# A change to a kernel

A Trainium2 kernel in raw Bass. Each change is traced through the code before it is run; then its result is given, and at the end why.

## The inputs

From the reference program:

~~~python
D_MODEL = 1024
BATCH = 1
SEQ = 512
DEPTH = 1
N_HEADS_A = 8
HEAD_DIM_A = 64
N_IDX_HEADS = 16
IDX_DIM = 64
TOPK_MAX = 256
N_HEADS_B = 8
QK_NOPE_DIM = 64
QK_ROPE_DIM = 32
V_DIM_B = 64
Q_LORA = 384
KV_LORA = 256
D_MIX = N_HEADS_A * HEAD_DIM_A + N_HEADS_B * V_DIM_B
D_FF = 2816
ROPE_THETA = 10000.0
EPS = 1e-6
Q_BLOCK = 128
PROJ_SIZES = (
    N_HEADS_A * HEAD_DIM_A,
    HEAD_DIM_A,
    HEAD_DIM_A,
    N_IDX_HEADS * IDX_DIM,
    IDX_DIM,
    N_IDX_HEADS,
    Q_LORA,
    KV_LORA,
    QK_ROPE_DIM,
)
D_PROJ = sum(PROJ_SIZES)
CTX_LEN = 256
GRID_W = 64
D_CONV = 1024
CONV_W = 3
N_Q_HEADS = 8
N_KV_HEADS = 2
HEAD_DIM = 128
GROUP = N_Q_HEADS // N_KV_HEADS
N_MOD = 9
Q_W = N_Q_HEADS * HEAD_DIM
KV_W = N_KV_HEADS * HEAD_DIM
PIECE_WIDTHS = (D_CONV, D_CONV, D_CONV, Q_W, KV_W, KV_W, 2 * D_MODEL)
D_IN = int(sum(PIECE_WIDTHS))
SPLITS = tuple(int(s) for s in np.cumsum(PIECE_WIDTHS)[:-1])
_drawn_inputs = setup_inputs
def setup_inputs(seed=0):
    out = dict(first_inputs(seed))
    for name, value in second_inputs(seed + 1).items():
        if name != "x":
            out[name + "_2"] = value
    return out
def setup_inputs(seed=0):
    import zlib
    import numpy as np
    out = dict(_drawn_inputs(seed))
    spreads = {}
    factors = {'g_q_lat': 5.279,
     'g_kv_lat': 3.717,
     'ctx_2': 8.0,
     'c_ctx_2': 3.475,
     'b_mod_2': 2.702,
     'norm1_g_2': 3.57,
     'norm3_g_2': 3.589,
     'q_norm_g_2': 8.0,
     'k_norm_g_2': 8.0}
    for name, (base, spread) in spreads.items():
        noise = np.random.default_rng([zlib.crc32(name.encode()), seed]).standard_normal(out[name].shape)
        drawn = base * np.exp(spread * noise) if base else spread * noise
        out[name] = __import__('jax').numpy.asarray(drawn.astype(out[name].dtype))
    for name, factor in factors.items():
        out[name] = (out[name] * factor).astype(out[name].dtype)
    return out
~~~

## The kernel

This version passes the check below. Parts that the changes do not touch are left out, as marked.

~~~python
import concourse.bass as bass
from concourse import mybir
from contextlib import ExitStack
P = 128
F32 = mybir.dt.float32
F32R = mybir.dt.float32r
ACT = mybir.ActivationFunctionType
ALU = mybir.AluOpType
AX = mybir.AxisListType
ds = bass.ds
T, TC, D, DFF = 512, 256, 1024, 2816
KD = D // P
# ... lines 13 to 21 left out
IDX_HEADS, TOPK = 16, 128
# ... lines 23 to 25 left out
W_IN_TILES = ([("qi", j, 640 + j * P) for j in range(8)] + [("misc", 0, None), ("kv", 0, 512)]
# ... lines 27 to 37 left out
class Count:
    def __init__(self, sem):
        self.sem, self.n, self.turn = sem, 0, 0
    def inc(self, ins):
        self.n += 1
        return ins.then_inc(self.sem, 1)
    def settle(self, eng, ins):
        self.inc(ins)
        eng.wait_ge(self.sem, self.turn + self.n)
def build(nc, inp, out):
    ctx = ExitStack()
    with ctx:
        def sb(name, shape, dt=F32, st=ctx):
            return st.enter_context(nc.sbuf_tensor(name, shape, dt))
        def sem(name):
            return ctx.enter_context(nc.semaphore(name))
# ... lines 54 to 59 left out
        NLF = sb("NLF", [P, KD, T + TC], F32, nf)
        nf.close()
        NL = sb("NL", [P, KD, T + TC], F32R)
# ... lines 63 to 65 left out
        RAW = [sb(f"RAW{s}", [P, SLOT]) for s in range(2)]
# ... lines 67 to 69 left out
        WH = [sb(f"WH{s}", [P, SLOT], F32R) for s in range(2)]
        WL = [sb(f"WL{s}", [P, SLOT], F32R) for s in range(2)]
# ... lines 72 to 76 left out
        SAR, VAR = sb("SAR", [P, 2, T + TC], F32R, sr), sb("VAR", [P, 2, T + TC], F32R, sr)
        sr.close()
        SA = sb("SA", [P, 2, T + TC])
        VA = sb("VA", [P, 2, T + TC])
        RB = sb("RB", [P, T])
# ... lines 82 to 86 left out
        RT = sb("RT", [P, 3 * NT])
# ... lines 88 to 98 left out
        OUTB = sb("OUTB", [P, NT, D], F32, late)
        late.close()
        MW = [sb(f"MW{s}", [P, KD // 2, 2 * P], F32, ff) for s in range(2)]
# ... lines 102 to 115 left out
        VAP = sb("VAP", [P, NT, 2, P], F32, a1)
# ... lines 117 to 119 left out
        PERM = NLF[:, 0:2, T:T + TC].rearrange("p a (b c) -> p a b c", b=2)
        M8 = sb("M8", [P, 8], F32, a1)
        WI = sb("WI", [P, NT, IDX_HEADS], F32, a1)
# ... lines 123 to 149 left out
        B = [PS[:, i * 512:(i + 1) * 512] for i in range(8)]
        G, U, CG, CU = (B[0], B[2]), (B[1], B[3]), (B[4], B[6]), (B[5], B[7])
# ... lines 152 to 166 left out
        x_sq, x_rms = sem("x_sq"), sem("x_rms")
        first_loaded, first_hi, first_lo = sem("first_loaded"), sem("first_hi"), sem("first_lo")
        norm_lo2 = sem("norm_lo2")
# ... lines 170 to 176 stand in the diff
        ix_hi, ix_split = sem("ix_hi"), sem("ix_split")
        v_zero, v_mm, v_out = sem("v_zero"), sem("v_mm"), sem("v_out")
        pj_rope, pj_y, pj_cos, pj_sw, pj_rot = (sem(f"pj_{c}") for c in ("rope", "y", "cos", "sw", "rot"))
# ... lines 180 to 213 left out
        def loaded(b0, u, i=0):
            return i * 32 + 16 * sum(dmas[(b0 + u) % 2:b0 + u + 1:2])
# ... lines 216 to 232 left out
        MACC = RB[:, :].rearrange("p (v c) -> p v c", v=2)
        PAIR0 = {0: 0, 8: 4, 12: 6, 20: 10, 24: 12, 30: 15, 38: 19, 42: BOTH, 50: BOTH + 4, 54: BOTH + 6, 62: BOTH + 10,
                 66: BOTH + 12}
        assert M0["ffn3"] + NF + 8 == 2 * MOD_PAIRS
        def vectors(m0):
            return 2 if PAIR0[m0] < BOTH else 1
        def flipped(m0):
            return CXIN[:, 1:2, :] if m0 >= M0["ffn3"] else VA[:, :, T:T + TC]
# ... lines 241 to 264 left out
        def wait(eng, s, value):
            if value is not None:
                eng.wait_ge(s, value)
        VF, SF = VA[:, :, :].rearrange("p a t -> p (a t)"), SA[:, :, :].rearrange("p a t -> p (a t)")
        norms = []
        class Norm:
            def __init__(self, src, n, tok, gain, dst=None, shift=None, ready=None, early=False, rows=False):
                self.src, self.n, self.tok, self.gain, self.dst, self.shift = src, n, tok, gain, dst, shift
                self.ready = ready
                self.base, self.no = sum(m.n for m in norms if m.applied), sum(not m.rows for m in norms)
                self.rows, self.sq = rows, sum(m.n for m in norms if not m.rows)
# ... lines 276 to 278 left out
                self.lo, self.lo2 = sum(m.n - len(m.pooled) for m in norms if m.dst), sum(len(m.pooled) for m in norms)
                self.mm, self.acc = sum(m.sums for m in norms), sum(m.n - 2 for m in norms if m.early)
                self.low = sum(m.n for m in norms if m.dst)
                self.cols = tok // P
                self.dg = sum(m.cols for m in norms)
# ... lines 284 to 289 left out
        def scaled(m, k):
            return VF[:, (k % 3) * T:(k % 3 + 1) * T] if m.tok == T else VA[:, k % 2, T:T + TC]
# ... lines 292 to 297 left out
        def squares(m, k):
# ... lines 299 to 302 left out
            if m.tok < T:
                return SA[:, k % 2, T:T + TC]
            return VA[:, 0, 0:m.tok] if m.early and k == 0 else SA[:, k % 2, 0:m.tok]
        def x_src(k):
            return X[:, k, :]
        def n_dst(k):
            return NH[:, k, 0:T], NL[:, k, 0:T]
        def items_of(n):
            found = []
            for half, t in enumerate(W_IN_TILES[2 * n:2 * n + 2]):
                name, j = t[0], t[1]
                found += {"qi": [("rope", half, VA[:, half, 0:T])] if name == "qi" else None,
                          "qa": [("rope", half, QA[:, j, :])] if name == "qa" else None,
                          "misc": [("twice", half, VA[:, half, 0:T]), ("kr", half, None), ("wi", half, None)],
                          "kv": [("twice", half, KA[:, :]), ("va", half, None)], "lat": []}[name]
            return found
        ITEMS = [items_of(n) for n in range(10)]
        ITEM0 = [sum(len(x) for x in ITEMS[:n]) for n in range(11)]
# ... lines 321 to 329 stand in the diff
        NG = len(UNITS) // PER_GROUP
        def q_scores(u):
            kind, h, q = UNITS[u]
            keys = (q + 1) * P
            if kind == "b":
# ... lines 335 to 341 left out
        def qa_spare(j):
            return NL[64:128, 2 + 2 * (j % 2):4 + 2 * (j % 2), T:T + TC]
# ... lines 344 to 347 left out
        def pt_of(u):
            kind, h, q = UNITS[u]
            i = q if kind == "b" else h // 2
# ... lines 351 to 363 left out
        IX0 = {n: sum(2 * len(IN_W[m]) for m in IN_W if m < n) for n in range(6, 11)}
# ... lines 365 to 381 left out
        def low_of(j, q0, q1):
            if q0 == 1:
                return NL[:, 2 + j // 2, T + (j % 2) * P:T + (j % 2 + 1) * P]
# ... lines 385 to 396 left out
        def scaled_by(kind, u):
            return len([x for x in range(u + 1) if by_dve(x) == kind])
# ... lines 399 to 450 left out
        def modulated(which, src, tok, dst, ready, early=False, rows=False):
# ... lines 452 to 474 left out
        def q_bank(i):
            return (G, U)[i % 2][(q_b + i // 2) % 2]
# ... lines 477 to 495 left out
        def _(sp):
# ... lines 497 to 517 left out
            def gate_up(b0, n, wg, cg, wu, cu, m0=None):
                for b, j, s, _ in stage(sp, b0, n):
                    wait(sp, w_lo, after(b, -1))
# ... lines 521 to 525 left out
            def pairs(b0, n, w, k0, kn, c0, straight=False, m0=None):
                for b, j, s, _ in stage(sp, b0, n, straight):
                    if b0 == ba_b and j < 2:
                        sp.wait_ge(at2_s, 16 * (j + 1))
                    wait(sp, w_lo, after(b, -1))
# ... lines 531 to 536 left out
            def ffn(stages, wg, cg, wu, cu, wd, last=False, name=None):
                k0, m0 = 0, M0.get(name)
                for c, (kn, (bg, bd)) in enumerate(zip(CHUNKS, stages)):
                    gate_up(bg, kn, wg, cg + k0 * P, wu, cu + k0 * P, m0)
                    m1 = None if m0 is None else m0 + kn
                    m1 = None if last_mods(name, c) == 1 else m1
                    pairs(bd, KD // 2, wd, k0, kn, 0, last and c == 2, m1)
                    m0 = None if m1 is None or last_mods(name, c) == 2 else m1 + KD // 2
# ... lines 545 to 553 stand in the diff
                    for c0, width, at in (MISC if name == "misc" else ((c, P, 0),)):
                        sp.dma_start(raw[:, half, :, at:at + width],
                                     w_in[:, c0:c0 + width].rearrange("(k p) n -> p k n", p=P)).then_inc(w_loaded[s], 16)
                if n == 1:
                    sp.wait_ge(pe_done, w_in_b)
                    sp.wait_ge(mod_s, 8 * M0["ffn2"])
                    sp.dma_start(TA[:, :, :], inp["rope64"]).then_inc(a_loaded, 16)
                    for j in range(4):
                        sp.dma_start(TB[32 * j:32 * j + 32, :, :], inp["rope96"][64:96]).then_inc(a_loaded, 16)
# ... lines 563 to 568 stand in the diff
                             w_ukv[k * P:(k + 1) * P].rearrange("p (h c) -> p h c", h=HB)[:, :, 64:128])\
                    .then_inc(w_loaded[s], 16)
# ... lines 571 to 576 stand in the diff
                    for c0, c1, at in ((64, 96, 256), (0, 64, 0)):
                        sp.dma_start(RAW[s][:, k * 384 + at:k * 384 + at + 4 * (c1 - c0)]
                                     .rearrange("p (h c) -> p h c", h=4), rows[:, :, c0:c1]).then_inc(w_loaded[s], 16)
                for k in range(2):
# ... lines 581 to 622 left out
            def exchanged(done):
                for r in range(0, P, 32):
                    sp.dma_start(MX[r:r + 32, :, :], VA[r ^ 32:(r ^ 32) + 32, :, 0:T]).then_inc(done, 16)
# ... lines 626 to 645 left out
        def _(pe):
# ... lines 647 to 684 left out
            def norm_spread(m, banks_free):
                wait(pe, psum_free, banks_free)
# ... lines 687 to 698 left out
            def begin(b):
# ... lines 700 to 703 left out
                wait(pe, psum_free, after(b, -1))
            def tile(outs, wt, xs, kn, ready=None, m=None, between=None):
                for k in range(kn):
# ... lines 707 to 709 left out
                    if m is not None:
                        (o,), ((xh, xl),) = outs, xs
                        pe.wait_ge(norm_hi, m.low + k + 1)
# ... lines 713 to 725 left out
            def tiles(outs, wt, xs, kn, ready=None, m=None, within=None, halves=None, between=None):
# ... lines 727 to 729 left out
                for i, k in enumerate(ks):
# ... lines 731 to 736 left out
                    if m is not None:
                        pe.wait_ge(norm_hi, m.low + k + 1)
# ... lines 739 to 823 left out
            xb = [[[G[s][:, :]] for s in range(2)], [[U[s][:, :]] for s in range(2)]]
            xcb = [[[G[s][:, :], CG[s][:, 0:TC]] for s in range(2)], [[U[s][:, :], CU[s][:, 0:TC]] for s in range(2)]]
            XS = [part(NH, NL, 0, T)]
            XCS = XS + [part(NH, NL, T, T + TC)]
            HS = [part(HH, HL, 0, T)]
            HCS = HS + [part(HH, HL, T, T + TC)]
            def ffn(stages, m, h0, xs, hs, banks, last=False):
                for c, (kn, (bg, bd)) in enumerate(zip(CHUNKS, stages)):
# ... lines 832 to 841 left out
            x_spread(NT - 1)
            busy(8)
            ffn(ffn1, norm1, H0["ffn1"], XS, HS, xb)
            norm(norm_mix, w_in_b)
# ... lines 846 to 851 stand in the diff
                        pe.wait_ge(rope_out, i - 1)
                    o = B[4 + i % 2]
# ... lines 854 to 866 stand in the diff
                        p = {"twice": 2, "kr": 3}[kind]
                        last = pe.matmul(o[:, :], PERM[:, p // 2, p % 2, :], src, start=True, stop=True)
                    last.then_inc(rope_mm, 1)
            def values(t):
# ... lines 871 to 876 left out
                for k in range(2):
                    xh, xl = (z[:, (3, 7)[k], t * P:(t + 1) * P] for z in (NH, NL))
# ... lines 879 to 883 left out
            def index_pair(n):
                if n == 0:
                    pe.wait_ge(ix_split, 17)
                    pe.wait_ge(rope_out, ITEM0[5])
                if n == IX0[8] + 2:
                    pe.wait_ge(rope_out, ITEM0[10])
                if n == N1:
                    pe.wait_ge(psum_free, v_b)
                for i in (n, n + 1):
                    wait(pe, ix_relu, ix_bank_free(i))
# ... lines 894 to 902 left out
            for n in range(10):
# ... lines 904 to 920 left out
                if n == 0:
                    last = tiles(((G[s][:, :],), (U[s][:, :],)), wt, XS, KD, m=norm_mix)
                for half in range(len(W_IN_TILES[2 * n:2 * n + 2])) if n else ():
                    last = tile(((G, U)[half][s][:, :],), lambda k: wt(half, k), XS, KD, between=index_between(half))
# ... lines 925 to 931 stand in the diff
            def three(o, wh, wl, xh, xl, first, final):
                pe.matmul(o, wh, xh, start=first, stop=False)
                pe.matmul(o, wh, xl, start=False, stop=False)
                return pe.matmul(o, wl, xh, start=False, stop=final)
            def rope_product(n):
# ... lines 937 to 940 left out
                for k in range(3):
                    c = k * 384 + 256
                    wh, wl = (z[s][:, c:c + P] for z in (WH, WL))
                    last = three(B[6][:, :], wh, wl, NH[:, k, 0:T], NL[:, k, 0:T], k == 0, k == 2)
                last.then_inc(pj_rope, 1)
            def key_product(n, p):
# ... lines 947 to 949 left out
                elif n:
                    pe.wait_ge(pj_key_out, 2)
                elif p:
                    pe.wait_ge(ix_relu, len(INDEX))
                o = key_bank(n, p)
                for k in range(2):
                    c = 1152 + k * 256 + p * P
                    last = three(o[:, :], WH[s][:, c:c + P], WL[s][:, c:c + P],
                                 NH[:, (3, 7)[k], 0:T], NL[:, (3, 7)[k], 0:T], k == 0, k == 1)
                last.then_inc(pj_key, 1)
            def query_product(n, p):
# ... lines 961 to 963 left out
                elif n:
                    pe.wait_ge(pj_query_out, 4 * n - 2)
                for k in range(3):
                    c = k * 384 + p * P
                    wh, wl = (z[s][:, c:c + P] for z in (WH, WL))
                    last = three(B[5 + p][:, :], wh, wl, NH[:, k, 0:T], NL[:, k, 0:T], k == 0, k == 2)
# ... lines 970 to 1028 left out
            def values_step(j, t):
# ... lines 1030 to 1043 left out
                ins = pe.matmul(value_bank(g)[:, c0:T], v, pt_half(x)[:, t, c0:T], start=x == 0 and t == 0, stop=x == 1 and last)
                if last:
                    ins.then_inc(at_p, 1)
# ... lines 1047 to 1134 left out
            def key_sums():
                for i in range(2 * KVC):
# ... lines 1137 to 1142 left out
                    pe.matmul(o, ones[:, :], SA[:, h, at], start=True, stop=True).then_inc(hk_mm, 1)
# ... lines 1144 to 1246 left out
        def _(act):
            def split(s, at, b, cols=SLOT):
                act.wait_ge(w_loaded[1 - s], at)
                wait(act, pe_done, after(b, 0))
                act.activation(WH[1 - s][:, 0:cols], RAW[1 - s][:, 0:cols], ACT.Copy).then_inc(w_hi, 1)
# ... lines 1252 to 1274 left out
            def norm_high(m, k0=0, k1=None):
                if m.dst:
                    for k in range(k0, k1 or m.n):
# ... lines 1278 to 1281 left out
                        if m.shift:
                            ins = act.activation(m.dst(k)[0], scaled(m, k), ACT.Identity, bias=m.shift(k))
                        else:
                            ins = act.activation(m.dst(k)[0], scaled(m, k), ACT.Copy)
                        ins.then_inc(norm_hi, 1)
# ... lines 1287 to 1291 left out
            def ctx_work(j):
# ... lines 1293 to 1301 left out
                if 0 < j < 3:
                    for n in (2 * j - 2, 2 * j - 1):
                        act.wait_ge(ctx_tp, n + 1)
                        act.activation(CX[:, (n % 2) * 4:(n % 2) * 4 + 4, (n // 2) * P:(n // 2 + 1) * P],
                                       B[6 + n % 2][:, :].rearrange("p (f c) -> p f c", f=4), ACT.Copy).then_inc(ctx_out, 1)
            def gate_up(b0, n, tok, func=ACT.Silu, ahead=False, high=None):
                for b, j, s, at in stage(act, b0, n, high is not None, lead=2 if ahead else 0):
# ... lines 1309 to 1313 left out
                    wait(act, psum_free, after(b, -1))
                    if tok > T:
                        act.activation(SA[:, s, T:tok], CG[s][:, 0:tok - T], func)
                    act.activation(SA[:, s, 0:T], G[s][:, :], func).then_inc(gate_done, 1)
# ... lines 1318 to 1341 left out
            def out_copied(k):
                act.wait_ge(ot_done, k + 1)
                act.activation(OUTB[:, :, k * P:(k + 1) * P], B[4 + k % 3][:, :].rearrange("p (t c) -> p t c", t=NT),
                               ACT.Copy).then_inc(ot_out, 1)
            def ffn(stages, tok, m, ahead=True):
                for c, (kn, (bg, bd)) in enumerate(zip(CHUNKS, stages)):
                    ctx = m is norm_x1
                    gate_up(bg, kn, tok, ahead=ahead and c == 0, high=norm_c1 if ctx and c == 1 else None)
# ... lines 1350 to 1360 left out
            for h in range(2):
                act.wait_ge((first_loaded, w_loaded[0])[h], 16)
                ins = act.activation(WH[0][:, h * D:(h + 1) * D], RAW[0][:, h * D:(h + 1) * D], ACT.Copy)
                ins.then_inc((first_hi, w_hi)[h], 1)
            norm_high(norm1)
            act.wait_ge(v_loaded, 16)
            for v, name in enumerate(("c", "c_ctx")):
# ... lines 1368 to 1371 left out
            def index_relu(n):
                act.wait_ge(ix_mm, n + 1)
                wait(act, ix_acc, ix_slot_free(n))
                keys = (INDEX[n][0] + 1) * P
                act.activation(ix_relu_slot(n)[:, 0:keys], B[IX_BANK[n]][:, 0:keys], ACT.Relu).then_inc(ix_relu, 1)
            for n in range(10):
# ... lines 1378 to 1380 left out
                if n == 8:
                    act.activation(warm[:, :], eps[:, :], ACT.Sqrt)
                    act.wait_ge(rope_out, ITEM0[10])
                    norm_squares(norm_q, 0, 2)
                elif n == 9:
                    norm_squares(norm_q, 2, 3)
                for i in range(IX0.get(n, 0), IX0.get(n + 1, 0) if n in IN_W else 0):
                    index_relu(i)
                for i, half in enumerate(COPIED[n], COPY0[n]):
# ... lines 1390 to 1399 stand in the diff
            norm_squares(norm_kv, 1, 2)
            norm_high(norm_q, 0, 2)
            norm_root(norm_kv)
            norm_high(norm_q, 2, 3)
            def rope_copied(n):
# ... lines 1405 to 1407 left out
                act.activation(rope_y_of(n), B[6][:, :], ACT.Copy).then_inc(pj_y, 1)
            for n in range(N1, len(INDEX)):
# ... lines 1410 to 1413 left out
                for t in range(NT):
                    if n == VALUES_AT[t]:
# ... lines 1416 to 1420 left out
                        act.activation(o[:, :, 0, 0:64], v[:, :, 0, :], ACT.Copy)
                        act.activation(o[:, :, 1, 64:128], v[:, :, 1, :], ACT.Copy).then_inc(v_out, 1)
# ... lines 1423 to 1425 left out
            def queries_copied(n, p):
                act.wait_ge(pj_query, 2 * n + p + 1)
                for i in (2 * p, 2 * p + 1):
                    if n:
                        act.wait_ge(at_s, 4 * i + 4)
                    act.activation(QB[half_rows(i), i, :], B[5 + p][half_rows(i), :], ACT.Copy).then_inc(pj_query_out, 1)
# ... lines 1432 to 1439 left out
            def normalised(u):
# ... lines 1441 to 1443 left out
                act.activation(p, p, ACT.Copy, scale=stat(DEN, u)).then_inc(at_r, 1)
            def turned(u):
# ... lines 1446 to 1450 left out
                act.activation(pt_of(u), B[2 + u % 2][:, 0:keys].rearrange("p (s q) -> p s q", q=P), ACT.Copy)\
                    .then_inc(at_c, 1)
            def heads(g):
# ... lines 1454 to 1456 left out
                act.activation(o, i, ACT.Copy).then_inc(at_h, 1)
# ... lines 1458 to 1489 left out
            act.activation(RB[:, :], B[4][:, :], ACT.Copy).then_inc(f_rb, 1)
# ... lines 1491 to 1513 left out
            for h in range(KVC):
                act.activation(SA[:, h, 0:T], KXB[h], ACT.Square).then_inc(hk_sq, 1)
            for h in range(KVC):
                act.activation(SA[:, h, T:T + TC], KCB[h], ACT.Square).then_inc(hk_sq, 1)
            def q_high(i):
                act.wait_ge(hn_out, i + 1)
                act.activation(two(QT[:, i, :]), q_full(i), ACT.Copy).then_inc(hn_hi, 1)
            for b in range(q_b, v2_b):
# ... lines 1522 to 1531 left out
                for i in (2 * (b - q_b), 2 * (b - q_b) + 1):
                    if i >= 2:
                        act.wait_ge(hn_mm, i - 1)
                    act.activation(SA[:, i % 2, 0:T], q_bank(i), ACT.Square).then_inc(hn_sq, 1)
            def k_high(h):
                act.wait_ge(hk_out, h + 1)
                act.activation(KT[:, h, :], KTF[:, h, :], ACT.Copy).then_inc(hk_hi, 1)
# ... lines 1539 to 1553 left out
            def turned2(u):
                n = u // 4
                for x in range(2):
# ... lines 1557 to 1559 left out
                    act.activation(pt2_of(n, x, u % 4),
                                   B[4 + x][:, 0:3 * P].rearrange("p (t q) -> p t q", q=P),
                                   ACT.Copy).then_inc(at2_c, 1)
            def heads2(n):
                act.wait_ge(at2_v, n + 1)
                g, q = n // NT, n % NT
                act.activation(NH[:, g * 4:g * 4 + 4, q * P:(q + 1) * P],
                               o_bank(n)[:, :].rearrange("p (h q) -> p h q", h=4), ACT.Copy).then_inc(at2_h, 1)
            for u in range(1 - AHEAD, len(UNITS2)):
# ... lines 1569 to 1572 left out
                if SPLIT_AT <= u < SPLIT_AT + 8 and (u - SPLIT_AT) % 2 == 0:
# ... lines 1574 to 1576 left out
                    act.activation(WH[s][:, at], RAW[s][:, at], ACT.Copy).then_inc(w_hi if i == 3 else w_part, 1)
# ... lines 1578 to 1593 left out
            act.activation(OUTB[:, 1, :], OUTB[:, 1, :], ACT.Copy, scale=RT[:, 1:2]).then_inc(out_ready[1], 1)
        @block.vector
        def _(dve):
            own = Count(dve_s)
            def split(s, b, cols=SLOT):
                dve.wait_ge(w_hi, b + 2)
                dve.tensor_tensor(WL[1 - s][:, 0:cols], RAW[1 - s][:, 0:cols], WH[1 - s][:, 0:cols].bitcast(F32),
                                  ALU.subtract).then_inc(w_lo, 1)
# ... lines 1602 to 1609 left out
            def norm_scaled(m, k):
# ... lines 1611 to 1616 left out
                dve.scalar_tensor_tensor(out=o, in0=m.src(k), scalar=m.gain(k), in1=norm_bank(m)[:, 0:m.tok],
                                         op0=ALU.mult, op1=ALU.mult).then_inc(norm_x, 1)
            def norm_low(m, k):
                if k in m.pooled:
                    return
                dve.wait_ge(norm_hi, m.low + k + 1)
                h, l = m.dst(k)
                if m.shift:
                    ins = dve.scalar_tensor_tensor(out=l, in0=scaled(m, k), scalar=m.shift(k),
                                                   in1=h.bitcast(F32), op0=ALU.add, op1=ALU.subtract)
                else:
                    ins = dve.tensor_tensor(l, scaled(m, k), h.bitcast(F32), ALU.subtract)
                ins.then_inc(norm_lo, 1)
# ... lines 1630 to 1639 left out
            def mods(b0, j, s, m0):
# ... lines 1641 to 1644 left out
                if t == 0:
                    wait(dve, mod_z, None if isinstance(j, int) and j + m0 == 0 else j + m0)
                for k in range(KD // 2):
                    for v in range(nv):
                        n = nv * k + v
                        c = CV2[:, t * (KD // 2) + k, v:v + 1]
                        if n < nv and t == 0:
                            ins = dve.tensor_scalar(summed(m0)[:, v, :], MW[t][:, k, :], c, None, ALU.mult)
                        else:
                            dve.wait_ge(mod_s, j * 8 + (8 * m0 + (n - 1 if nv == 2 else 2 * n)))
                            ins = dve.scalar_tensor_tensor(out=summed(m0)[:, v, :], in0=MW[t][:, k, :], scalar=c,
                                                           in1=summed(m0)[:, v, :], op0=ALU.mult, op1=ALU.add)
                        ins.then_inc(mod_s, 2 // nv)
# ... lines 1658 to 1718 left out
            def gate_up(b0, n, tok, g0, h0, m0=None, low=None):
                for b, j, s, at in stage(dve, b0, n, low is not None, lead=2 if b0 in (ffn3[0][0], ffn2[0][0]) else 0):
# ... lines 1721 to 1736 left out
                    wait(dve, h_split, after(j + h0, -1))
                    if tok > T:
                        dve.tensor_tensor(VA[:, s, T:tok], SA[:, s, T:tok], CU[s][:, 0:tok - T], ALU.mult)
                    dve.tensor_tensor(VA[:, s, 0:T], SA[:, s, 0:T], U[s][:, :], ALU.mult).then_inc(psum_free, 1)
# ... lines 1741 to 1779 left out
            def out_scaled(k):
                dve.tensor_scalar(XG[:, k, :], X[:, k, :], vec("final", k), None, ALU.mult).then_inc(xg_done, 1)
            def ffn(stages, tok, name, by, by_ctx=None, last=False):
                g0, h0, m0 = G0[name], H0[name], M0.get(name)
                for c, (kn, (bg, bd)) in enumerate(zip(CHUNKS, stages)):
# ... lines 1785 to 1804 left out
            dve.tensor_tensor(WL[0][:, 0:D], RAW[0][:, 0:D], WH[0][:, 0:D].bitcast(F32), ALU.subtract).then_inc(first_lo, 1)
# ... lines 1806 to 1810 left out
            for q in range(4):
                fold = FOLD[:, 0:32]
                if q:
                    own.settle(dve, dve.tensor_tensor(fold, fold, ident[:, q * 32:q * 32 + 32], ALU.add))
                else:
                    own.settle(dve, dve.tensor_copy(fold, ident[:, 0:32]))
# ... lines 1817 to 1820 left out
            def index_sum(n):
# ... lines 1822 to 1825 left out
                wait(dve, ix_acc, ix_before(n))
                dve.scalar_tensor_tensor(out=acc, in0=ix_relu_slot(n)[:, 0:keys], scalar=WI[:, q, h:h + 1],
                                         in1=acc if ix_before(n) else CM[:, (NT - 1 - q) * P:T],
                                         op0=ALU.mult, op1=ALU.add).then_inc(ix_acc, 1)
            def select():
                for q in range(1, NT):
                    dve.wait_ge(ix_acc, IDX_HEADS if q == 1 else len(INDEX))
                    acc = BIAS[:, q - 1, 0:(q + 1) * P]
                    for r in range(TOPK // 8):
                        own.inc(dve.max(M8[:, :], acc))
                        n = own.n
                        yield
                        dve.wait_ge(dve_s, n)
                        own.inc(dve.match_replace(acc, M8[:, :], acc, 3 * NEG * 1e7))
                        n = own.n
                        yield
                        dve.wait_ge(dve_s, n)
                    own.settle(dve, dve.tensor_scalar(acc, acc, 2 * NEG * 1e7, NEG, ALU.is_gt, ALU.mult))
# ... lines 1844 to 1846 left out
                    next(selection, None)
            for n in range(10):
                b = w_in_b + n
                s = b % 2
# ... lines 1851 to 1857 stand in the diff
                    if n >= 8:
                        selected(1)
                if n == 9:
                    norm_inverse(norm_q)
                    selected(4)
                dve.wait_ge(pe_done, b + 1)
                for i, half in enumerate(COPIED[n], COPY0[n]):
# ... lines 1865 to 1875 stand in the diff
                        own.settle(dve, dve.tensor_tensor(VA[:, half, 0:T], y[:, :], TA[:, 0, :], ALU.mult))
                    if kind == "kr":
                        own.settle(dve, dve.tensor_tensor(KPE[64:96, :], y[64:96, :], TB[64:96, 0, :], ALU.mult))
                for half, t in enumerate(W_IN_TILES[2 * n:2 * n + 2]):
# ... lines 1880 to 1893 stand in the diff
                    if kind == "wi":
                        ins = dve.tensor_scalar(WI[:, :, :], turned[:, :, 96:96 + IDX_HEADS],
                                                float(IDX_HEADS * 64) ** -0.5, None, ALU.mult)
                    elif kind == "va":
                        dve.tensor_copy(VAP[:, :, 0, 0:64], turned[:, :, 64:128])
                        ins = dve.tensor_copy(VAP[:, :, 1, 64:128], turned[:, :, 64:128])
                    else:
# ... lines 1901 to 1907 stand in the diff
                    dve.wait_ge(rope_out, i + 1)
            norm_scaled(norm_q, 0)
            norm_scaled(norm_q, 1)
# ... lines 1911 to 1919 left out
            def rope_cos(n):
                dve.wait_ge(pj_y, n + 1)
                own.settle(dve, dve.tensor_tensor(RB[:, :], B[6][:, :], TB[:, 0, :], ALU.mult))
                dve.sem_inc(pj_cos, 1)
            def rope_sum(n):
# ... lines 1925 to 1928 left out
                own.settle(dve, dve.tensor_tensor(rotated_of(n), swap_bank(n)[:, :], TB[:, 1, :], ALU.mult))
                dve.tensor_tensor(rotated_of(n), rotated_of(n), RB[:, :], ALU.add).then_inc(pj_rot, 1)
            for n in range(N1 + 2, len(INDEX)):
                if n == SPLIT_PJ:
                    split(v_b % 2, v_b, PJ_COLS)
                elif n == ROPE_AT + 2:
                    rope_cos(0)
                elif n == SWAP_AT + 2:
# ... lines 1937 to 1951 left out
            def split_part(b, i):
                s, at = b % 2, slice(i * T, min((i + 1) * T, PJ_COLS if b == pj_b + 1 else SLOT))
                last = dve.tensor_tensor(WL[s][:, at], RAW[s][:, at], WH[s][:, at].bitcast(F32), ALU.subtract)
                if i == 3:
                    last.then_inc(w_lo, 1)
            def masked(u):
                kind, h, q = UNITS[u]
# ... lines 1959 to 1962 left out
                elif u == 1:
                    for i in range(4):
                        dve.wait_ge(pe_query[i], 16)
                bias = CM[:, (NT - 1 - q) * P:T] if kind == "b" or q == 0 else BIAS[:, q - 1, 0:keys]
                scale = float(96 if kind == "b" else 64) ** -0.5
# ... lines 1968 to 1970 left out
            def inverse(u):
# ... lines 1972 to 1974 left out
                else:
                    p = p_slot(u)[:, 0:(UNITS[u][2] + 1) * P]
                    own.settle(dve, dve.reciprocal(stat(DEN, u), stat(DEN, u)))
                    dve.tensor_scalar(p, p, stat(DEN, u), None, ALU.mult).then_inc(at_q, 1)
            def heads(g):
                dve.wait_ge(at_h, g + 1)
                i = value_bank(g)[:, :] if g < 4 else value_bank(g)[:, :].rearrange("p (h q) -> p h q", h=4)
                dve.tensor_tensor(heads_out(g, NL), i, heads_out(g, NH).bitcast(F32), ALU.subtract).then_inc(at_o, 1)
# ... lines 1983 to 2026 left out
            dve.memset(VA[:, :, 0:T + 2:T + 1], 0.0).then_inc(conv_s, 1)
            for b, j, s, at in stage(dve, conv_b, KD):
# ... lines 2029 to 2031 left out
                dve.tensor_tensor(VA[:, s, 1:T + 1], SA[:, s, 0:T], U[s][:, :], ALU.mult).then_inc(psum_free, 1)
                dve.wait_ge(psum_free, b + 1)
                o = M[:, ds(j, 1), :].rearrange("p a t -> p (a t)")
                for tap in range(3):
                    w = vecs[:, ds(j + (VEC["conv"][0] + tap * KD), 1)]
                    src = VA[:, s, tap:tap + T]
                    if tap == 0:
                        dve.tensor_scalar(o, src, w, None, ALU.mult).then_inc(conv_s, 1)
# ... lines 2040 to 2060 left out
            for b, j, s, at in stage(dve, gc_b, KD):
# ... lines 2062 to 2064 left out
                dve.tensor_tensor(M[:, ds(j, 1), :].rearrange("p a t -> p (a t)"), SA[:, s, 0:T], U[s][:, :],
                                  ALU.mult).then_inc(psum_free, 1)
# ... lines 2067 to 2085 left out
            for h in range(KVC):
                dve.wait_ge(hk_sq, h + 1)
                dve.tensor_scalar(VA[:, h, 0:T], KXB[h], vec("k_norm"), None, ALU.mult).then_inc(hk_z, 1)
            dve.wait_ge(hk_sq, 2 * KVC)
            for h in range(KVC):
                dve.tensor_scalar(KTF[:, h, 0:TC], KCB[h], vec("k_norm"), None, ALU.mult).then_inc(hk_z, 1)
            dve.wait_ge(hk_z, 2 * KVC)
            for b in range(q_b, v2_b):
# ... lines 2094 to 2103 left out
                for i in (2 * n, 2 * n + 1):
                    dve.wait_ge(hn_sq, i + 1)
                    dve.tensor_scalar(VA[:, i % 2, 0:T], q_bank(i), vec("q_norm"), None, ALU.mult).then_inc(hn_z, 1)
                dve.wait_ge(hn_z, 2 * n + 2)
                dve.sem_inc(psum_free, 1)
            def maximum2(u):
# ... lines 2110 to 2116 left out
                dve.tensor_scalar(nm, nm, q_root(g, e, q), None, ALU.mult).then_inc(at2_m, 1)
# ... lines 2118 to 2138 left out
            def normalised2(u):
# ... lines 2140 to 2143 left out
                dve.tensor_scalar(p, p, d, None, ALU.mult).then_inc(at2_r, 1)
# ... lines 2145 to 2150 left out
            for u in range(len(UNITS2)):
                normalised2(u)
                if SPLIT_AT < u <= SPLIT_AT + 8 and (u - SPLIT_AT) % 2 == 1:
# ... lines 2154 to 2156 left out
                    ins = dve.tensor_tensor(WL[s][:, at], RAW[s][:, at], WH[s][:, at].bitcast(F32), ALU.subtract)
                    if i == 3:
                        ins.then_inc(w_lo, 1)
# ... lines 2160 to 2165 left out
            for b, j, s, at in stage(dve, ba_b, KD // 2, True):
# ... lines 2167 to 2172 left out
                for half in range(2):
                    dve.wait_ge(dve_s, own.n)
# ... lines 2175 to 2183 left out
            for t in (0, 2, 3):
                ins = dve.tensor_scalar(OUTB[:, t, :], OUTB[:, t, :], RT[:, t:t + 1], None, ALU.mult)
                ins.then_inc(out_ready[t], 1)
        @block.gpsimd
        def _(pool):
            def hidden(b0, n, tok, g0):
                for b, j, s, _ in stage(pool, b0, n):
# ... lines 2191 to 2193 left out
                    pool.tensor_copy(h, VA[:, s, 0:tok]).then_inc(pool_s, 1)
                    pool.wait_ge(pool_s, j + (g0 + 1))
                    pool.tensor_tensor(l, VA[:, s, 0:tok], h.bitcast(F32), ALU.subtract).then_inc(h_split, 1)
# ... lines 2197 to 2200 left out
            def branch(b0, h_to, l_to, y0):
                for b, j, s, _ in stage(pool, b0, KD // 2, True):
                    pool.wait_ge(psum_free, b + 1)
                    for half in range(2):
                        t = 2 * j + half
                        pool.tensor_copy(h_to[:, t, :], VA[:, half, 0:T]).then_inc(y_part, 1)
# ... lines 2207 to 2222 left out
            def lows(m):
                for k in m.pooled:
                    pool.wait_ge(norm_hi, m.low + k + 1)
                    h, l = m.dst(k)
                    pool.tensor_tensor(l, scaled(m, k), h.bitcast(F32), ALU.subtract).then_inc(norm_lo2, 1)
# ... lines 2228 to 2235 left out
            for i in range(9):
                n, half = divmod(i, 2)
                pool.wait_ge(rope_out, ITEM0[n] + half + 1)
# ... lines 2239 to 2247 left out
                else:
                    pool.tensor_tensor(KIL[:, :], y, hi.bitcast(F32), ALU.subtract).then_inc(ix_split, 1)
# ... lines 2250 to 2252 left out
            pool.wait_ge(rope_out, ITEM0[10])
# ... lines 2254 to 2259 left out
            for j in range(4):
                pool.tensor_copy(qa_high(j), two_halves(QA[:, j, :])).then_inc(qa_hi, 1)
                pool.wait_ge(qa_hi, j + 1)
                pool.tensor_tensor(two_halves(QAR[:, j, :]), two_halves(QA[:, j, :]), qa_high(j).bitcast(F32),
                                   ALU.subtract).then_inc(qa_lo, 1)
            high = NL[:, 6:8, T:T + TC]
            pool.tensor_copy(high[0:64], two_halves(KA[0:64, :])).then_inc(ka_hi, 1)
# ... lines 2267 to 2307 left out
def _constants():
    import numpy as np
    f32 = np.float32
    def rope(dim):
# ... lines 2312 to 2358 left out
~~~

## The check

Each version is built for the chip and then run in the instruction-level simulator with its race detector on. The run must end, and the outputs must be finite and agree with the reference within bounds. A version can fail by a data race, a semaphore race, a deadlock, NaN or inf, wrong values, a read of memory that it has not written, or a refusal by the build. The simulator fills memory that was never written with NaN and refuses most reads of bytes that still belong to an earlier tile.

## Change 1, to the kernel above

~~~diff
--- before.py
+++ after.py
@@ -170,7 +170,7 @@
         out_r = sem("out_r")
         xg_done, ot_done, ot_out, out_ready = sem("xg_done"), sem("ot_done"), sem("ot_out"), [sem(f"out_ready{t}") for t in range(NT)]
         rope_y, rope_mm, rope_out = sem("rope_y"), sem("rope_mm"), sem("rope_out")
-        rope_low, perm_r = sem("rope_low"), sem("perm_r")
+        rope_x = sem("rope_x")
         lat_out = sem("lat_out")
         a_loaded = sem("a_loaded")
         ix_mm, ix_relu, ix_acc = sem("ix_mm"), sem("ix_relu"), sem("ix_acc")
@@ -321,9 +321,13 @@
         COPIED = [[h for h, t in enumerate(W_IN_TILES[2 * n:2 * n + 2]) if t[0] != "lat"] for n in range(10)]
         COPY0 = [sum(len(x) for x in COPIED[:n]) for n in range(11)]
         ROPES = [x[0] == "rope" for found in ITEMS for x in found]
-        PERMR = NL[:, 6, T:T + P]
-        def rope_parts(i, half):
-            return SAR[:, half, 0:T], (SAR, VAR)[half][:, :, T:T + TC]
+        TURNS = [not x for x in ROPES]
+        def exchanged_of(half):
+            return (SA, VA)[half][:, :, T:T + TC]
+        def done_items(n, half):
+            return ITEM0[n] + len([x for x in ITEMS[n] if x[1] <= half])
+        def by_two(x):
+            return x.rearrange("p (a t) -> p a t", a=2)
         UNITS = [("b", h, q) for h in range(HB) for q in range(NT)] + \
             [("a", h, q) for q in range(NT) for h in (*range(0, HA, 2), *range(1, HA, 2))]
         PER_GROUP = 8
@@ -545,9 +549,18 @@
                     k0 += kn
             ffn(ffn1, inp["w1_gate"][0], 0, inp["w1_up"][0], 0, inp["w1_down"][0], name="ffn1")
             w_in, w_uq, w_ukv = inp["w_in"][0], inp["w_uq"][0], inp["w_ukv"][0]
+            def rope_exchanged(n):
+                for half, y in enumerate(COPIED[n]):
+                    if W_IN_TILES[2 * n + y][0] in ("qi", "qa"):
+                        sp.wait_ge(rope_y, COPY0[n] + half + 1)
+                        for r in range(0, P, 32):
+                            sp.dma_start(exchanged_of(y)[r:r + 32],
+                                         by_two(SA[r ^ 32:(r ^ 32) + 32, y, 0:T])).then_inc(rope_x, 16)
             for n in range(10):
                 b = w_in_b + n
                 s = b % 2
+                if n >= 3:
+                    rope_exchanged(n - 3)
                 sp.wait_ge(w_lo, b - 1)
                 raw = RAW[s][:, :].rearrange("p (h k c) -> p h k c", h=2, k=KD)
                 for half, (name, j, c) in enumerate(W_IN_TILES[2 * n:2 * n + 2]):
@@ -563,6 +576,7 @@
                     sp.dma_start(PERM, inp["perms"].rearrange("p (a b) c -> p a b c", a=2)).then_inc(a_loaded, 16)
                     sp.dma_start(CM[:, :], inp["causal"]).then_inc(a_loaded, 16)
             s = v_b % 2
+            rope_exchanged(7)
             sp.wait_ge(w_lo, v_b - 1)
             for k in range(2):
                 sp.dma_start(RAW[s][:, k * 512:(k + 1) * 512].rearrange("p (h c) -> p h c", h=HB),
@@ -571,6 +585,7 @@
             for n in range(2):
                 b = pj_b + n
                 s = b % 2
+                rope_exchanged(8 + n)
                 sp.wait_ge(w_lo, b - 1)
                 for k in range(3):
                     rows = w_uq[k * P:(k + 1) * P, n * 384:(n + 1) * 384].rearrange("p (h c) -> p h c", h=4)
@@ -846,6 +861,9 @@
             def items(n, i0=0, i1=None):
                 for i, (kind, half, _) in list(enumerate(ITEMS[n], ITEM0[n]))[i0:i1]:
                     y = COPY0[n] + COPIED[n].index(half)
+                    if kind == "rope":
+                        assert y % 2 == half
+                        continue
                     src = SA[:, y % 2, 0:T]
                     pe.wait_ge(rope_y, y + 1)
                     if i >= 2:
@@ -854,13 +872,6 @@
                     if kind in ("wi", "va"):
                         for t in range(NT):
                             last = pe.transpose(o[:, t * P:(t + 1) * P], src[:, t * P:(t + 1) * P], ident[:, :])
-                    elif kind == "rope":
-                        assert y % 2 == half
-                        pe.wait_ge(rope_low, sum(ROPES[:i + 1]))
-                        high, low = rope_parts(i, half)
-                        pe.matmul(o[:, :], PERMR, high, start=True, stop=False)
-                        last = pe.matmul(o[:, :].rearrange("p (a t) -> p a t", a=2), PERMR, low,
-                                         start=False, stop=True)
                     else:
                         if kind == "twice":
                             pe.matmul(B[6 + i % 2][:, :], PERM[:, 0, 1, :], src, start=True, stop=True)
@@ -925,7 +936,6 @@
                     if half == 0:
                         if n == 1:
                             pe.wait_ge(a_loaded, 16 * A_LOADS)
-                            pe.wait_ge(perm_r, 1)
                         if len(W_IN_TILES[2 * n:2 * n + 2]) == 2:
                             items(n - 1, 0, 2)
                 last.then_inc(pe_done, 1)
@@ -1390,10 +1400,9 @@
                     if i == COPY0[n]:
                         act.wait_ge(pe_done, b + 1)
                     if i >= 2:
-                        done = [ITEM0[m] + len([x for x in ITEMS[m] if x[1] <= h]) for m in range(10) for h in COPIED[m]]
-                        act.wait_ge(rope_mm, done[i - 2])
-                    to = SAR if W_IN_TILES[2 * n + half][0] in ("qi", "qa") else SA
-                    act.activation(to[:, i % 2, 0:T], (G, U)[half][b % 2][:, :], ACT.Copy).then_inc(rope_y, 1)
+                        done = [done_items(m, h) for m in range(10) for h in COPIED[m]]
+                        act.wait_ge(rope_out, done[i - 2])
+                    act.activation(SA[:, i % 2, 0:T], (G, U)[half][b % 2][:, :], ACT.Copy).then_inc(rope_y, 1)
                 if n == 9:
                     norm_root(norm_q)
                     norm_squares(norm_kv, 0, 1)
@@ -1851,7 +1860,6 @@
                 if n == 0:
                     split(s, b)
                     dve.wait_ge(a_loaded, 16 * A_LOADS)
-                    dve.tensor_copy(PERMR, PERM[:, 0, 0, :]).then_inc(perm_r, 1)
                     own.settle(dve, dve.memset(VAP[:, :, :, :], 0.0))
                 for i in range(IX0.get(n, 0), IX0.get(n + 1, 0) if n in IN_W else 0):
                     index_sum(i)
@@ -1865,11 +1873,6 @@
                     dve.wait_ge(rope_y, i + 1)
                 for i, (kind, half, _) in enumerate(ITEMS[n], ITEM0[n]):
                     y = (G, U)[half][s]
-                    if kind == "rope":
-                        high, low = rope_parts(i, half)
-                        dve.tensor_tensor(low, y[:, :].rearrange("p (a t) -> p a t", a=2),
-                                          high.bitcast(F32).rearrange("p (a t) -> p a t", a=2), ALU.subtract)\
-                            .then_inc(rope_low, 1)
                     if kind in ("rope", "twice"):
                         wait(dve, ix_split, split_of(n - 1, half) if n else None)
                     if kind == "rope":
@@ -1880,14 +1883,16 @@
                     if t[0] == "lat":
                         own.settle(dve, dve.tensor_copy(CQ[:, t[1], :], (G, U)[half][s][:, :]))
                         dve.sem_inc(lat_out, 1)
-                wait(dve, rope_low, sum(ROPES[:ITEM0[n + 1]]) or None)
                 dve.sem_inc(psum_free, 1)
                 if n < 9:
                     split(1 - s, b + 1, SLOT // 2 if n >= 7 else SLOT)
                 if n >= 8:
                     selected(3 if n == 8 else 2)
                 for i, (kind, half, dst) in enumerate(ITEMS[n], ITEM0[n]):
-                    dve.wait_ge(rope_mm, i + 1)
+                    if kind == "rope":
+                        dve.wait_ge(rope_x, 64 * sum(ROPES[:i + 1]))
+                    else:
+                        dve.wait_ge(rope_mm, sum(TURNS[:i + 1]))
                     o = B[4 + i % 2]
                     if kind in ("wi", "va"):
                         turned = o[:, :].rearrange("p (t c) -> p t c", c=P)
@@ -1901,7 +1906,11 @@
                         r, tab = (slice(64, 96), TB) if kind == "kr" else (slice(0, P), TA)
                         if kind == "twice":
                             own.settle(dve, dve.tensor_tensor(VA[:, half, 0:T], B[6 + i % 2][:, :], TA[:, 0, :], ALU.mult))
-                        own.settle(dve, dve.tensor_tensor(RB[r, :], o[r, :], tab[r, 1, :], ALU.mult))
+                        if kind == "rope":
+                            ins = dve.tensor_tensor(by_two(RB[:, :]), exchanged_of(half), by_two(tab[:, 1, :]), ALU.mult)
+                        else:
+                            ins = dve.tensor_tensor(RB[r, :], o[r, :], tab[r, 1, :], ALU.mult)
+                        own.settle(dve, ins)
                         a, d = (KPE[r, :], KPE[r, :]) if kind == "kr" else (VA[r, half, 0:T], dst)
                         ins = dve.tensor_tensor(d, a, RB[r, :], ALU.add)
                     ins.then_inc(rope_out, 1)
~~~

### Trace

1. Hunks, in order.
- Semaphores `rope_low` and `perm_r` go; `rope_x` comes.
- `PERMR` and `rope_parts` go. `TURNS`, `exchanged_of` (ctx columns T:T+TC of SA or VA, two parts of 256), `done_items` and `by_two` come.
- SP gains `rope_exchanged(n)`: four 32-partition DMAs per rope tile, each +16 on `rope_x`. It is called at w_in trips 3 to 9 for n-3, then for 7, 8 and 9.
- PE skips rope items in `items` and drops `perm_r`.
- ACT waits on `rope_out` instead of `rope_mm` and always writes SA.
- DVE loses the PERMR copy, the low part and the `rope_low` wait. It waits on `rope_x` or a TURNS count of `rope_mm`, and multiplies the exchanged block by table 1.

2. Tile order. The visible part of `W_IN_TILES` gives qi at n = 0..3, then misc and kv at n = 4. `act.wait_ge(rope_out, ITEM0[10])` at ACT trip 8 implies that no item remains at trips 8 and 9. From the sizes there are 4 qa tiles and 5 lat tiles, so qa sits at n = 5 and 6. Items number 8 + 3 + 2 + 4 = 17, 12 of them rope.

3. Can SP's new waits close a cycle? DVE's `split(s, b)` splits block b+1 (`w_hi, b + 2`), so DVE trip n calls it with b+1 and splits block w_in_b+n+2 before its items. SP loads that block at trip n+2. `rope_exchanged(n)` comes at trip n+3, before that trip's load. At n = 0, SP loads blocks 0, 1 and 2, then waits `rope_y` 1 and 2. ACT produces those after `pe_done` with no `rope_out` wait, because i < 2. DVE splits block 2 and then waits `rope_x`.
Middle trip, n = 4: it has no qi or qa, so SP issues nothing for it. ACT's copy for n = 5 half 0 (i = 10) waits `rope_out` done[8], the misc items, fed by PE. Last exchange, n = 6: SP trip 9 issues it first thing. Trip 8's load needed `w_lo` w_in_b+7, which is block +6, split in DVE trip 4. ACT trip 8 waits for all 17 items, and SP does not depend on that. ACT's own split positions are left out; with block b+2 loaded before the exchange of n, no printed wait points backwards. No cycle appears.

4. Does the `rope_mm` count match? PE increments once per non-rope item, in item order. DVE waits `sum(TURNS[:i + 1])`: item 8 (the first misc item) waits 1, item 12 waits 5. There are five turns. The bank guard `pe.wait_ge(rope_out, i - 1)` still covers the item two back in B[4+i%2]. It agrees.

5. Are PSUM reads released too early without the `rope_low` wait? For a rope tile DVE's remaining read of y is the TA[:, 0] product, wrapped in `own.settle`, so it completes before `dve.sem_inc(psum_free, 1)`. ACT's read of that bank completes before `rope_y`, on which DVE waits. Both readers are closed.

6. Operands. The DMA source is SA[r^32 rows, y, 0:T] viewed as [32, 2, 256], the destination [32, 2, 256]; dim 0 alone steps partitions and both are fp32. DVE multiplies [P, 2, 256] views of RB, SA/VA and TA, all starting at partition 0, so there are no mixed quadrants. The swap r^32 is the same as in the existing `exchanged`. Whether table 1 carries the sign or PERM did stands in left-out constants.

7. Who else holds the ctx columns? `scaled` for norm_mix flattens VA across them. Its readers (norm_high, norm_low, pooled lows) feed PE's first block, whose `pe_done` precedes ACT's `rope_y`, and SP's DMA waits on that. The replaced `rope_parts` low half used the same bytes over nearly the same interval. Ix relu slots are left out.

8. Reuse of SA[:, y, 0:T] and the exchanged block. ACT's copy i waits `rope_out` done[i-2], and SP's next DMA into the same block waits for that copy. This holds provided the DVE multiply really came after its own item's DMAs. So the question is whether `rope_x` proves it.

9. Trace `rope_x` for n = 0. SP waits `rope_y` >= 1 and issues DMAs a0..a3 for half 0 (destination SA ctx). It then waits `rope_y` >= 2 and issues b0..b3 for half 1 (destination VA ctx). Nothing makes SP wait for a0..a3. ACT's second copy has i = 1, so it has no `rope_out` wait. At SP trip 3 both copies may be long finished, and all eight DMAs are in flight on one semaphore, for a total of 128.
DVE item 0 waits `64 * sum(ROPES[:1])` = 64; item 1 waits 128. The first wait can be met by increments from a0..a3 mixed with early ones from b0, with a3 still writing SA[96:128, :, T:T+TC].

10. Does being on one SP queue order them? The Trainium skill's DMA page says that completion is not FIFO per issuing engine, that each DMA posts increments from several engines separately, and that two in-flight DMAs sharing one semaphore let a wait pass before the first has landed. Four DMAs per item and one total are sound only at the last value; 64 is an intermediate value. The neighbouring code keeps such waits apart: `first_loaded` against `w_loaded[0]`, `pe_query[i]` per item, `w_loaded[s]` per slot.

11. Does it recur? At n = 1 the copies i = 2 and 3 wait `rope_out` 1 and 2. The i = 3 copy waits for item 1 only, not for item 2's exchange, so halves 0 and 1 of n = 1 overlap again with waits 192 and 256. The pattern repeats on each pair of rope tiles. Between trips the chain through `rope_out` and `rope_y` does close the count: trip 1's DMAs follow waits that needed 128.

12. Weighing. Deadlock, PSUM release, counts and operand shapes close on printed lines; table sign and relu slots stay unseen. The fault is the 64 wait on `rope_x`, which increments from half 0's and half 1's DMAs can both meet. It would also leave the read of `exchanged_of(0)` unordered with the DMA, but the ambiguity of the wait is met first. The forecast is a semaphore race report at the first rope item. What remains for a pass is a detector that takes same-queue DMAs as ordered.

Verdict before the run: it fails with a semaphore race (chance of passing: 17 in 100).

### Result

The version failed with a semaphore race.

~~~text
SemaphoreRace: DVE (I-13558) waits for semaphore $150 rope_x >= 64, which can be met by SP (I-401) (incremented it to 16), SP (I-402) (incremented it to 32), SP (I-403) (incremented it to 48), SP (I-404) (incremented it to 64) and also by SP (I-406) (incremented it to 80), SP (I-407) (incremented it to 96), SP (I-408) (incremented it to 112), SP (I-409) (incremented it to 128): on hardware the wait may pass after either.
~~~

## Trying a fix

Step 9 found this fault. I-401 to I-404 are half 0's DMAs, which bring `rope_x` to 64; I-406 to I-409 are half 1's, up to 128. The DVE wait for 64 accepts a mix of both. A repair needs one count per half, which also guards each exchanged block separately.

~~~diff
--- before.py
+++ after.py
@@ -171,5 +171,5 @@
         xg_done, ot_done, ot_out, out_ready = sem("xg_done"), sem("ot_done"), sem("ot_out"), [sem(f"out_ready{t}") for t in range(NT)]
         rope_y, rope_mm, rope_out = sem("rope_y"), sem("rope_mm"), sem("rope_out")
-        rope_x = sem("rope_x")
+        rope_x = [sem(f"rope_x{h}") for h in range(2)]
         lat_out = sem("lat_out")
         a_loaded = sem("a_loaded")
@@ -556,5 +556,5 @@
                         for r in range(0, P, 32):
                             sp.dma_start(exchanged_of(y)[r:r + 32],
-                                         by_two(SA[r ^ 32:(r ^ 32) + 32, y, 0:T])).then_inc(rope_x, 16)
+                                         by_two(SA[r ^ 32:(r ^ 32) + 32, y, 0:T])).then_inc(rope_x[y], 16)
             for n in range(10):
                 b = w_in_b + n
@@ -1891,5 +1891,5 @@
                 for i, (kind, half, dst) in enumerate(ITEMS[n], ITEM0[n]):
                     if kind == "rope":
-                        dve.wait_ge(rope_x, 64 * sum(ROPES[:i + 1]))
+                        dve.wait_ge(rope_x[half], 64 * len([x for m in range(n + 1) for x in ITEMS[m] if x[:2] == ("rope", half)]))
                     else:
                         dve.wait_ge(rope_mm, sum(TURNS[:i + 1]))
~~~

Each wait now asks for all increments issued so far on its half's semaphore. The next four on that half follow ACT's copy, which waits for `rope_out` of the earlier item, so they come after the DVE wait. One semaphore more is needed. The sign in table 1, the left-out relu slots over the ctx columns and other left-out users of those bytes could still hide a second fault, but a pass is more likely. Chance of passing: 75 in 100.

The patched version passed the check.

The pass confirms the count per half and, in the simulator, the exchange without `PERMR`; it was not run on a chip. The patch cures the fault and adds no wait; it costs one semaphore and keeps the overlap of the two halves. One count per half is not the only repair: a wait by SP for the full earlier total before each group would also serve, but would give up the overlap. In the forecast, "waits for `rope_out` of the earlier item" fails after the misc and kv trip: there the copy waits for a later non-rope item, which still orders it.

## Why change 1 failed

The deciding rule is on the Trainium skill's DMA page: completion is not FIFO per issuing engine, and two in-flight DMAs sharing a semaphore can satisfy a wait before the first has landed. A chip could thus multiply stale ctx columns.

Before the change no DMA fed the exchange: DVE wrote the low part itself, PE waited for it by `rope_low`, and DVE waited for `rope_mm`, one increment per item.

The trace in hindsight. Step 9 decided it. Step 11 is false in "Between trips the chain through `rope_out` and `rope_y` does close the count: trip 1's DMAs follow waits that needed 128". Copy i = 2 waits `rope_out` 1, which needs 64; copy i = 3 is the one that waits for `rope_out` 2, which needs 128. So item 2's DMAs can also overlap item 1's, and the wait for 128 is ambiguous too; the split by half removes that as well. The tile order in step 2, ACT's splits in step 3, the table sign in step 6 and the relu slots in step 7 rested on left-out lines. The patched version keeps the swap, so these caused no failure in the check.

To carry over. When a change puts several groups of DMAs on one semaphore, from one queue or from several, list which groups can be in flight together and test each intermediate wait value. Groups in flight together need separate semaphores, unless the only wait on them is for their full total. A later group may share the semaphore when it is issued after the wait for the earlier total, or after that total has been reached.
